# A change to a kernel

A Trainium2 kernel in raw Bass. Each change is traced through the code before it is run; then its result is given, and at the end why.

## The inputs

From the reference program:

~~~python
D_MODEL = 1024
BATCH = 1
SEQ = 512
DEPTH = 1
CHUNK = 64
N_MIXERS = 3
N_LAYERS_A = len(range(0, DEPTH, N_MIXERS))
N_LAYERS_B = len(range(1, DEPTH, N_MIXERS))
N_LAYERS_C = len(range(2, DEPTH, N_MIXERS))
RMS_EPS = 1e-6
D_FF = 4 * D_MODEL
CONV_W = 4
GDN_DK = 128
GDN_DV = 128
GDN_HEADS = D_MODEL // GDN_DK
GDN_QK = GDN_HEADS * GDN_DK
GDN_V = GDN_HEADS * GDN_DV
GDN_CONV_CH = 2 * GDN_QK + GDN_V
GDN_IN = GDN_CONV_CH + GDN_V + 2 * GDN_HEADS
S5_GROUP = 16
S5_GROUPS = D_MODEL // S5_GROUP
S5_STATE = 64
M2_INNER = 2 * D_MODEL
M2_HEAD_DIM = 64
M2_HEADS = M2_INNER // M2_HEAD_DIM
M2_GROUPS = 8
M2_HPG = M2_HEADS // M2_GROUPS
M2_STATE = 128
M2_BC = M2_GROUPS * M2_STATE
M2_CONV_CH = M2_INNER + 2 * M2_BC
M2_IN = M2_INNER + M2_CONV_CH + M2_HEADS
HEAD_DIM = 64
CONV_HEADS = 4
ATTN_HEADS = 8
SGU_HEADS = 4
CONV_W_2 = CONV_HEADS * HEAD_DIM
ATTN_W = ATTN_HEADS * HEAD_DIM
SGU_W = SGU_HEADS * HEAD_DIM
D_MIX = CONV_W_2 + ATTN_W + SGU_W
CONV_WIDTH = 3
def setup_inputs(seed=0):
    out = dict(first_inputs(seed))
    for name, value in second_inputs(seed + 1).items():
        if name != "x":
            out[name + "_2"] = value
    return out
def setup_inputs(seed=0):
    import zlib
    import numpy as np
    out = dict(_drawn_inputs(seed))
    spreads = {}
    factors = {'norm_mlp_g': 2.73,
     'gdn_o_norm_g': 3.709,
     'q_norm_g_2': 5.472,
     'k_norm_g_2': 7.43,
     'sgu_norm_g_2': 6.456,
     'sgu_b_2': 4.743,
     'norm3_g_2': 35.703}
    for name, (base, spread) in spreads.items():
        noise = np.random.default_rng([zlib.crc32(name.encode()), seed]).standard_normal(out[name].shape)
        drawn = base * np.exp(spread * noise) if base else spread * noise
        out[name] = __import__('jax').numpy.asarray(drawn.astype(out[name].dtype))
    for name, factor in factors.items():
        out[name] = (out[name] * factor).astype(out[name].dtype)
    return out
~~~

## The kernel

This version passes the check below. Parts that the changes do not touch are left out, as marked.

~~~python
from contextlib import ExitStack
import numpy as np
import concourse.bass as bass
from concourse import mybir
ACT = mybir.ActivationFunctionType
ALU = mybir.AluOpType
F32 = mybir.dt.float32
F32R = mybir.dt.float32r
P = 128
T = 512
D = 1024
KT = D // P
H = 8
C = T // P
# ... lines 15 to 17 left out
PAIRS = 4
TAPS = 4
HD = 64
# ... lines 21 to 27 left out
U_CONV = U_ATT + 4 * PAIRS
U_OUT2 = U_CONV + 6
U_FF2 = U_OUT2 + KT
U_GATE = U_FF2 + 16 * FF_GROUPS
U_END = U_GATE + KT
PC = {}
_n = 0
for _name, _width in (("mix_g", 8), ("mlp_g", 8), ("fin_g", 8), ("n1_g", 8), ("n2_g", 8), ("n3_g", 8),
                      ("conv_w", 96), ("conv2_w", 6), ("onorm_g", 1), ("q_g", 1), ("k_g", 1),
                      ("sgu_g", 2), ("a_log", 8), ("dt_b", 8)):
    PC[_name] = (_n, _n + _width)
    _n += _width
NPAR = _n
ZAT = ((0, 0, 0), (1, 0, T), (2, 0, 2 * T), (1, 3 * P, T + 3 * P))
ZBANK = ((0, T), (T, T), (2 * T, 2 * P))
ZW = 2 * T + 2 * P
CST = 1280
class Unit:
    def __init__(self, const, reg=0, per=0):
        if isinstance(reg, int):
            const, reg, per = const + reg * per, 0, 0
        assert per % 4 == 0
        self.const, self.reg, self.per = const, reg, per
    def plus(self, n):
        return Unit(self.const + n, self.reg, self.per)
    def number(self, n=0):
        return self.const + n if self.per == 0 else self.reg * self.per + (self.const + n)
    def half(self, n=0):
        return self.const // 2 + n if self.per == 0 else self.reg * (self.per // 2) + (self.const // 2 + n)
    def known_below(self, n):
        return self.per == 0 and self.const < n
def build(nc, a, out):
    ctx = ExitStack()
    with ctx:
        def sb(name, shape, dt=F32):
            return ctx.enter_context(nc.sbuf_tensor(name, shape, dt))
        def bank(name):
            return ctx.enter_context(nc.psum_tensor(name, [P, T], F32))
        def sem(name):
            return ctx.enter_context(nc.semaphore(name))
        h = sb("h", [P, KT, T])
        xh, xl = sb("xh", [P, KT, T], F32R), sb("xl", [P, KT, T], F32R)
        yh, yl = sb("yh", [P, KT, T], F32R), sb("yl", [P, KT, T], F32R)
# ... lines 71 to 76 left out
        xpad = sb("xpad", [P, T + 4])
        work = sb("work", [P, 29 * T])
        ident, ones, tri = keep[:, 0:P], keep[:, P:2 * P], keep[:, 2 * P:3 * P]
        def W(n, m=1):
            return work[:, n * T:(n + m) * T]
        def ch(ap, c):
            return ap[:, c * P:(c + 1) * P]
        def c3(ap):
            return ap.rearrange("p (c t) -> p c t", c=C)
        def ch5(ap, n):
            return ap[:, n * T:(n + 1) * T]
        def tc(table, c):
            return tcur[:, table * C + c:table * C + c + 1]
        def level_mask(n):
            s = 1 << n
            m = cst[:, n * HD:(n + 1) * HD].rearrange("p (g s) -> p g s", s=s)
            return m.unsqueeze(1).broadcast_to([P, C, HD // s, s])
        def chunk_halves(ap, n, second):
            return ap.rearrange("p (c g two s) -> p c g two s", c=C, two=2, s=1 << n)[:, :, :, second, :]
        def packed(ap, n):
            return ap[:, 0:C * HD].rearrange("p (c g s) -> p c g s", c=C, s=1 << n)
# ... lines 98 to 108 left out
        Ti, TT, Xs, kb, kd, vb = W(16), W(17), W(18), W(19), W(20), W(21)
        nw, qd, vn, eg, osq, yb = W(22), W(23), W(24), W(25), W(26), W(27)
        S = W(28)[:, 0:P]
# ... lines 112 to 119 left out
        ps = [bank(f"ps{n}") for n in range(6)]
        proj = nc.dram_tensor("proj", (P, KT, T), F32, kind="Internal").ap()
# ... lines 122 to 155 left out
        vt_mm, vt_d, z_d, abs_d, ez_d, lz_d, sp_d = (sem("v2_transposed"), sem("v2_copied"), sem("scores_ready"),
                                                    sem("abs_scores"), sem("exp_scores"), sem("ln_scores"),
                                                    sem("softplus_done"))
        lw_d, aw_d, av_d, ah_d, al_d = (sem("log_weights"), sem("weights_ready"), sem("attended"),
                                        sem("attended_hi"), sem("attended_lo"))
        qk_sq, qk_sum, qk_ln, qk_rs, qk_n = (sem("qk2_squared"), sem("qk2_sums"), sem("qk2_ln"), sem("qk2_rstd"),
                                             sem("qk2_normed"))
# ... lines 163 to 169 left out
        qr, kr, qs, ks = W(0), W(1), W(2), W(3)
        qn, kn, vr, vt = W(4), W(5), W(6), W(7)
        uv = W(8, 4)
        az, spz = W(12, 3)[:, 0:ZW], W(15, 3)[:, 0:ZW]
        aw = [W(18, 3)[:, 0:ZW], W(26, 3)[:, 0:ZW]]
        tscale = W(22)
        conv_in = [W(n) for n in (23, 24, 25, 6, 26, 27)]
        sq2, sum2, rf, r1 = W(20), W(19), W(18), W(17)
        ph, pl = yh[:, 0:2, :], yl[:, 0:2, :]
        praw = W(12, 2).rearrange("p (k t) -> p k t", k=2)
        stage = [W(8, 4), W(12, 4)]
        pp = W(4, 8)
        pp3 = pp.rearrange("p (k t) -> p k t", t=T)
# ... lines 183 to 188 stand in the diff
        blk = ch(cst, 3)
        wsT, bsT = cst[:, 4 * P:8 * P], cst[:, 8 * P:10 * P]
        block = ctx.enter_context(nc.Block())
        def exists(u):
            return u.per != 0 or u.const < U_END
        def load_unit(sp, n, b):
            if not isinstance(n, int) or n >= 2:
                sp.wait_ge(lo_done, n - 1)
            sp.dma_start(raw[b][:].unsqueeze(1), a["weights"][:, bass.ds(n, 1), :]).then_inc(w_in[b], 16)
        def load_units(sp, first, last):
            with sp.Fori(first // 2, last // 2) as n:
                for b in range(2):
                    load_unit(sp, n * 2 + b, b)
# ... lines 202 to 207 left out
        def split_hi(act, u):
# ... lines 209 to 211 left out
            nc.scalar.activation(slot(u)[0][:], raw[u.const % 2][:], ACT.Copy).then_inc(hi_done, 1)
        def split_lo(dve, u):
# ... lines 214 to 216 left out
            hi, lo = slot(u)
            nc.vector.tensor_tensor(lo[:], raw[u.const % 2][:], hi[:].bitcast(F32), ALU.subtract).then_inc(lo_done, 1)
# ... lines 219 to 222 left out
        def unit_steps(pe, u, mh, ml, gate=None, order=range(KT), freed=None):
# ... lines 224 to 228 left out
            for n, k in enumerate(order):
                if gate is not None:
                    gate(k)
                hi, lo = ch(whi, k), ch(wlo, k)
                nc.tensor.matmul(dst[:], hi, mh[:, k, :], start=(n == 0), stop=False)
                nc.tensor.matmul(dst[:], hi, ml[:, k, :], start=False, stop=False)
# ... lines 235 to 240 left out
        def run_unit(pe, u, mh, ml, gate=None, order=range(KT), freed=None):
            for _ in unit_steps(pe, u, mh, ml, gate, order, freed):
                pass
        @block.sync
        def _(sp):
# ... lines 246 to 254 left out
            sp.dma_start(cst[:, 0:6 * HD], a["levels"]).then_inc(s_cst, 16)
# ... lines 256 to 271 left out
        def pe_gate_steps(pe):
            def mm():
                pe.wait_ge(g_dve, 1)
                for k in range(KT):
                    hi, lo = wh[3][:, k * 16:(k + 1) * 16], wl[3][:, k * 16:(k + 1) * 16]
                    nc.tensor.matmul(ps[1][0:16, :], hi, xh[:, k, :], start=(k == 0), stop=False)
                    nc.tensor.matmul(ps[1][0:16, :], hi, xl[:, k, :], start=False, stop=False)
                    last = nc.tensor.matmul(ps[1][0:16, :], lo, xh[:, k, :], start=False, stop=(k == KT - 1))
                last.then_inc(g_pe, 1)
            def tr():
                pe.wait_ge(g_dve, 2)
                for c in range(C):
                    last = nc.tensor.transpose(ps[2][:, c * 16:(c + 1) * 16], ch(W(22), c)[0:16, :], ident[0:16, 0:16])
# ... lines 285 to 289 left out
            def row():
                pe.wait_ge(g_dve, 8)
                nc.tensor.transpose(ps[4][0:64, 0:P], tabs[:, 0:64], ident).then_inc(g_pe, 1)
            return [mm, tr, cum, row]
        def pe_ktr(pe, h):
            pe.wait_ge(k_silu, h + 1)
            for c in range(C):
                last = nc.tensor.transpose(ch(ps[2], c), ch(kc, c), ident)
            last.then_inc(ktr_d, 1)
        def pe_kk(pe, h):
            for c in range(C):
                last = nc.tensor.matmul(ch(ps[0], c), ch(kc, c), ch(kc, c), start=True, stop=True)
            last.then_inc(kk_d, 1)
        def pe_qk(pe, h):
            pe.wait_ge(q_silu, h + 1)
            if not isinstance(h, int) or h > 0:
                pe.wait_ge(nw_d, h)
            for c in range(C):
                last = nc.tensor.matmul(ch(ps[1], c), ch(kc, c), ch(qc, c), start=True, stop=True)
# ... lines 309 to 313 left out
        def pe_head_steps(pe, i, project):
            b = i - 1
            past = not isinstance(i, int) or i > 1
            def vtr():
                pe.wait_ge(v_silu, i)
                if past:
                    pe.wait_ge(vn_d, b * 4)
                for c in range(C):
                    last = nc.tensor.transpose(ch(ps[3], c), ch(vc, c), ident)
# ... lines 323 to 325 left out
            def x(n):
                def step():
                    pe.wait_ge(t_d, b * 6 + n)
                    small_tile()
                    for c in range(C):
                        if n < 5:
                            for lo in range(0, P, 32):
                                q = slice(lo, lo + 32)
                                last = nc.tensor.matmul(ch(ps[0], c)[q, q], ch(Lt, c)[q, q], ch(Ti, c)[q, q],
                                                        start=True, stop=True)
                        elif n == 5:
                            for lo in (0, HD):
                                one, two = slice(lo, lo + 32), slice(lo + 32, lo + HD)
                                last = nc.tensor.matmul(ch(ps[0], c)[two, one], ch(Lt, c)[one, two], ch(Ti, c)[one, one],
                                                        start=True, stop=True)
                        else:
                            last = nc.tensor.matmul(ps[0][HD:, c * HD:(c + 1) * HD], ch(Lt, c)[0:HD, HD:],
                                                    ch(Ti, c)[0:HD, 0:HD], start=True, stop=True)
                    last.then_inc(x_d, 1)
                return step
            def tx(n):
                def step():
                    pe.wait_ge(xs_d, b * 6 + n)
                    if n == 1:
                        pe.wait_ge(tt0_d, i)
                        pe.wait_ge(qkd_d, i)
                    else:
                        pe.wait_ge(tt_d, b * 6 + n - 1)
                    if n == 6:
                        pe.wait_ge(ktok_d, i)
                    small_tile()
                    for c in range(C):
                        if n < 5:
                            for lo in range(0, P, 32):
                                q = slice(lo, lo + 32)
                                to = slice(c * HD, (c + 1) * HD) if n == 1 else \
                                    slice(c * HD + lo // 2, c * HD + lo // 2 + 16)
                                last = nc.tensor.matmul(ps[1][q, to], ch(TT0 if n == 1 else TT, c)[q, q], Xs[q, to],
                                                        start=True, stop=True)
                        elif n == 5:
                            for lo in (0, HD):
                                two = slice(lo + 32, lo + HD)
                                to = slice(c * HD + lo // 2, c * HD + lo // 2 + 32)
                                last = nc.tensor.matmul(ps[1][two, to], ch(TT, c)[two, two], Xs[two, to],
                                                        start=True, stop=True)
                        else:
                            last = nc.tensor.matmul(ps[2][0:HD, c * HD:(c + 1) * HD], Xs[HD:, c * HD:(c + 1) * HD],
                                                    ch(TT, c)[HD:, HD:], start=True, stop=True)
                    last.then_inc(tx_d, 1)
                    if n == 2 and past:
                        pe_norm(pe, b)
                return step
            def w():
                pe.wait_ge(tt_d, i * 6)
                for c in range(1, C):
                    last = nc.tensor.matmul(ch(ps[1], c), ch(kb, c), ch(TT, c), start=True, stop=True)
# ... lines 382 to 384 left out
            def v(c):
                def step():
                    if c == 0:
                        pe.wait_ge(vb_d, i)
                    last = nc.tensor.matmul(ch(ps[3], c), ch(TT, c), ch(vb, c), start=True, stop=(c == 0))
                    if c > 0:
                        if c == 1:
                            pe.wait_ge(nw_d, i)
                        pe.wait_ge(s_d, b * 3 + c)
                        last = nc.tensor.matmul(ch(ps[3], c), ch(nw, c), S, start=False, stop=True)
                    last.then_inc(v_d, 1)
                    if c > 0:
                        if c == 1:
                            pe.wait_ge(qd_d, i)
                        nc.tensor.matmul(ch(ps[5], c), S, ch(qd, c), start=True, stop=False)
                    if c == 0 and project:
                        pe_kk(pe, i)
                return step
            def os(c):
                def step():
                    pe.wait_ge(vn_d, b * 4 + c + 1)
                    if c == 0 and past:
                        pe.wait_ge(oln, b)
                        pe.wait_ge(o1_d, b)
                    if c < C - 1:
                        nc.tensor.matmul(ps[4][:, 0:P], ch(kd, c), ch(vn, c), start=True, stop=True).then_inc(su_d, 1)
                    last = nc.tensor.matmul(ch(ps[5], c), ch(vn, c), ch(qkd, c), start=(c == 0), stop=True)
                    if c == C - 1:
                        last.then_inc(o_d, 1)
                    if c == 0 and project:
                        pe_qk(pe, i)
                return step
# ... lines 417 to 426 left out
        def pe_out_steps(pe):
            pe.wait_ge(yl_d, H - 2)
            units = [unit_steps(pe, Unit(U_OUT1 + n), yh, yl) for n in range(5)]
            for unit in units[:2]:
                for _ in range(KT - 2):
# ... lines 432 to 438 left out
            for unit in units[2:]:
                if unit is units[4]:
                    pe.wait_ge(nw_d, H)
                for _ in range(KT - 1):
# ... lines 443 to 445 left out
            for unit in units:
                for _ in unit:
                    pass
            yield
        def pe_gdn(pe, i, head, project, out_steps=None):
# ... lines 451 to 457 left out
            if head:
                fill = FIRST_FILL if isinstance(i, int) and i == 1 else FILL
                if project:
                    for _ in range(fill[0]):
                        next(todo)
                for at, step in enumerate(pe_head_steps(pe, i, project)):
                    step()
                    if project:
                        for _ in range(fill[at + 1]):
                            next(todo)
                    else:
                        for _ in range(LAST_FILL[at]):
                            next(out_steps)
            else:
                gates = dict(zip((8, 12, 17, 21), pe_gate_steps(pe)))
# ... lines 473 to 480 left out
                for _ in todo:
# ... lines 482 to 486 left out
            if project:
                for _ in todo:
# ... lines 489 to 505 left out
                run_unit(pe, u, yh, yl, gate, freed=freed if n == KT - 1 else None)
        def hid_count(base, g):
            return (0 if base == U_FF1 else FF_GROUPS * KT) + g * KT
        def rstd_mm(pe, sums):
            pe.wait_ge(accs_t, sums)
            nc.tensor.matmul(ps[0][:], ones, accb, start=True, stop=True).then_inc(rs_mm, 1)
        accb, rstd = W(27), W(28)
        yl_done = sem("hidden_split")
        hid_sq, hid_h = sem("hidden_squared"), sem("hidden_hi")
        def pe_pair_steps(pe, i):
            b = i - 1
            past = not isinstance(i, int) or i > 1
            def vtok():
                u = Unit(U_ATT - 4 + 2, i, 4)
# ... lines 520 to 542 stand in the diff
                        pe.wait_ge(ready, (b * 2 + n + 1) * 3)
# ... lines 544 to 550 stand in the diff
                                                        skip_group_check=True)
                    last.then_inc(lw_d, 1)
                return step
            def attend():
                pe.wait_ge(aw_d, i * 2)
                pe.wait_ge(vt_d, i)
                if past:
                    pe.wait_ge(al_d, b)
                for kb, (_, _, at) in enumerate(ZAT):
                    for n in range(2):
# ... lines 561 to 573 stand in the diff
            if n == 0:
                pe.wait_ge(p_lo, 1)
            else:
                pe.wait_ge(evac[(u - 1) % 2], (u - 1) // 2 + 1)
            for m in range(4):
                for k in range(2):
                    hi, lo = ch(wh[u % 4], k * 4 + m), ch(wl[u % 4], k * 4 + m)
                    nc.tensor.matmul(ps[2 + m][:], hi, ph[:, k, :], start=(k == 0), stop=False)
# ... lines 582 to 588 stand in the diff
                pe.wait_ge(s_cst, 32)
                def gate(k):
                    pe.wait_ge(xl_done, 2 * KT + k + 1)
                pe_proj(pe, 0)
                pe.wait_ge(accs_t, 2 * KT)
                nc.tensor.matmul(ps[0][:], ones, accb, start=True, stop=True).then_inc(rs2_mm, 1)
                pe.wait_ge(sums2, KT)
                nc.tensor.matmul(ps[1][:], ones, sum2, start=True, stop=True).then_inc(rs2_mm, 1)
                pe_proj(pe, 1)
                run_unit(pe, Unit(U_ATT), xh, xl, gate)
                run_unit(pe, Unit(U_ATT + 1), xh, xl)
                run_unit(pe, Unit(U_ATT + 2), xh, xl)
                pe_qk_sum(pe, i, 0)
                pe_qk_sum(pe, i, 1)
                run_unit(pe, Unit(U_ATT + 3), xh, xl)
                pe.wait_ge(tri_d, 2)
                return
            def units():
                for n in range(4):
                    yield from unit_steps(pe, Unit(U_ATT + n, i, 4), xh, xl)
            todo, done = units(), 0
            for at, step in enumerate(pe_pair_steps(pe, i)):
                step()
# ... lines 612 to 619 stand in the diff
            for t in range(2):
                pe.wait_ge(sg_sq, t + 1)
                nc.tensor.matmul(ps[5 - t][:], blk, (qs, ks)[t], start=True, stop=True).then_inc(sg_sum, 1)
            run_unit(pe, Unit(U_CONV + 4), xh, xl)
            for t in range(2):
                pe.wait_ge(sg_n, t + 1)
                for c in range(C):
                    last = nc.tensor.transpose(ch(ps[t], c), ch((qn, kn)[t], c), ident)
                last.then_inc(sg_tr, 1)
            last_unit = unit_steps(pe, Unit(U_CONV + 5), xh, xl)
            for _ in range(KT // 2):
                next(last_unit)
            pe.wait_ge(al_d, PAIRS)
            pe.wait_ge(sg_w, 1)
            for t in range(2):
                pe.wait_ge(sg_cp[t], 1)
                for c in range(C):
                    for n in range(2):
                        last = nc.tensor.matmul(ps[2 + t][HD * n:HD * (n + 1), c * P:(c + 1) * P],
                                                ch(vtok[t], c)[:, HD * n:HD * (n + 1)], ch(wsT, 2 * t + n),
                                                start=True, stop=True)
                last.then_inc(sg_mm, 1)
            for _ in last_unit:
                pass
        def mixed_gate(k):
            if k < 2:
                nc.tensor.wait_ge(y_lo, (1, 4)[k])
            elif k == 2:
                nc.tensor.wait_ge(al_d, PAIRS)
# ... lines 649 to 658 left out
        def _(pe):
# ... lines 660 to 680 left out
            for unit in firsts:
                for _ in range(4):
                    next(unit)
            for unit in firsts:
                for _ in unit:
# ... lines 686 to 692 left out
        def act_rstd(act, n, src, dst, scale):
# ... lines 694 to 696 left out
            nc.scalar.activation(dst, dst, ACT.Exp, scale=-0.5).then_inc(rst, 1)
        def act_gate_steps(act):
            def s1():
                act.wait_ge(g_dve, 4)
                nc.scalar.activation(small[:, 64:96], small[:, 0:32], ACT.Abs).then_inc(g_act, 1)
                act.wait_ge(g_act, 2)
                nc.scalar.activation(small[:, 64:96], small[:, 64:96], ACT.Exp, scale=-1.0).then_inc(g_act, 1)
                act.wait_ge(g_act, 3)
                nc.scalar.activation(small[:, 64:96], small[:, 64:96], ACT.Ln, bias=1.0).then_inc(g_act, 1)
                nc.scalar.activation(small[:, 128:160], small[:, 32:64], ACT.Exp, scale=-1.0).then_inc(g_act, 1)
                nc.scalar.activation(small[:, 160:168], par[:, PC["a_log"][0]:PC["a_log"][1]], ACT.Exp).then_inc(g_act, 1)
            def s2():
                act.wait_ge(g_dve, 8)
                nc.scalar.activation(tabs[:, 64:96], tabs[:, 0:32], ACT.Exp).then_inc(g_act, 1)
                nc.scalar.activation(tabs[:, 96:160], tabs[:, 96:160], ACT.Exp).then_inc(g_act, 1)
# ... lines 712 to 722 left out
        def act_decay(act, h):
            act.wait_ge(rows_in, h * 32 + 32)
            act.wait_ge(tcg_d, h + 1)
            if not isinstance(h, int) or h > 0:
                act.wait_ge(qkd_d, h)
            for c in range(C):
                ins = nc.scalar.activation(ch(dec, c), ch(grow, c), ACT.Relu, scale=-1.0, bias=tcg[:, c:c + 1])
            ins.then_inc(ua_d, 1)
            act.wait_ge(ua_d, h + 1)
            nc.scalar.activation(dec, dec, ACT.Exp, scale=-1.0).then_inc(dec_d, 1)
        def act_knorm(act, h):
            act.wait_ge(kap_d, h * 3 + 3)
            if not isinstance(h, int) or h > 0:
# ... lines 736 to 738 left out
            nc.scalar.activation(sqk, sqk, ACT.Exp, scale=0.5).then_inc(sk_d, 1)
        def act_onorm(act, i):
# ... lines 741 to 743 left out
            nc.scalar.activation(osq, osq, ACT.Exp, scale=-0.5).then_inc(ors, 1)
        def act_gdn(act, i, head, project):
            b = i - 1
            past = not isinstance(i, int) or i > 1
            def xcopy():
                act.wait_ge(x_d, b * 6 + 6)
                act.wait_ge(tx_d, b * 6 + 5)
                nc.scalar.activation(Xs[HD:, 0:C * HD], ps[0][HD:, 0:C * HD], ACT.Copy).then_inc(xs_d, 1)
            def first_tap(n):
# ... lines 753 to 763 left out
                nc.scalar.activation(buf, xpad[:, 3:3 + T], ACT.Copy, scale=cwc[:, tap:tap + 1]).then_inc(tap3_d, 1)
            def vn_copy(c):
# ... lines 766 to 768 left out
                nc.scalar.activation(ch(vn, c), ch(ps[3], c), ACT.Copy, scale=rhoc[:, c:c + 1]).then_inc(vn_d, 1)
            def silu(buf, tap_steps, done):
                act.wait_ge(conv_st, i * 9 + tap_steps)
                nc.scalar.activation(buf, buf, ACT.Silu).then_inc(done, 1)
            if not head:
# ... lines 774 to 790 left out
                nc.scalar.activation(eg, grow, ACT.Exp).then_inc(eg_d, 1)
# ... lines 792 to 802 left out
            if past:
                act.wait_ge(w_d, b)
                act.wait_ge(su_d, b * 3)
            for c in range(C):
                if c < C - 1:
                    nc.scalar.activation(ch(kd, c), ch(ps[2], c), ACT.Copy, scale=tc(3, c))
                if c > 0:
                    ins = nc.scalar.activation(ch(kb, c), ch(ps[2], c), ACT.Copy, scale=tc(2, c))
            ins.then_inc(ktok_d, 1)
            act.wait_ge(q_silu, i)
            if past:
# ... lines 814 to 819 left out
            if past:
                act.wait_ge(v_d, b * 4)
            for c in range(C):
                ins = nc.scalar.activation(ch(vb, c), ch(ps[3], c), ACT.Copy, scale=bsk[:, c:c + 1])
            ins.then_inc(vb_d, 1)
            if past:
# ... lines 826 to 831 left out
            if past:
# ... lines 833 to 843 left out
            if project:
                act.wait_ge(qd_d, i)
                nc.scalar.activation(eg, grow, ACT.Exp).then_inc(eg_d, 1)
# ... lines 847 to 862 left out
            if past:
# ... lines 864 to 869 left out
        def act_yh(act, i):
            act.wait_ge(yb_d, i)
            nc.scalar.activation(yh[:, bass.ds(i - 1, 1), :], yb.unsqueeze(1), ACT.Copy).then_inc(yh_d, 1)
        def act_nw(act, i):
            act.wait_ge(w_d, i)
            if not isinstance(i, int) or i > 1:
                act.wait_ge(v_d, (i - 1) * 4)
            nc.scalar.activation(nw[:, P:], ps[1][:, P:], ACT.Copy, scale=-1.0).then_inc(nw_d, 1)
        def act_gs(act, i):
            if not isinstance(i, int) or i > 1:
# ... lines 880 to 883 left out
        def act_norm_tile(act, m, b, half, gname):
# ... lines 885 to 887 left out
            nc.scalar.activation(xh[:, m, :], h[:, m, :], ACT.Copy, scale=pc(gname, m)).then_inc(xh_done, 1)
# ... lines 889 to 895 left out
        def act_mlp(act, base, g, first, last, gname):
            for n in range(KT):
# ... lines 898 to 903 left out
                if not isinstance(cnt, int) or cnt > 0:
# ... lines 905 to 907 left out
                nc.scalar.activation(yh[:, n, :], hs, ACT.Copy).then_inc(hid_h, 1)
            for n in range(KT):
# ... lines 910 to 912 left out
                if last and base == U_FF1 and n == KT - 1:
                    act.wait_ge(p_in, 16)
                    act.wait_ge(y_free, 1)
                    nc.scalar.activation(ph, praw, ACT.Copy).then_inc(p_hi, 1)
# ... lines 917 to 919 left out
        def act_rsqrt(act, buf, src, scale, summed, summed_n, ln_sem, rs_sem, n):
            act.wait_ge(summed, summed_n)
            nc.scalar.activation(buf, src, ACT.Ln, scale=scale, bias=EPS).then_inc(ln_sem, 1)
            act.wait_ge(ln_sem, n)
            nc.scalar.activation(buf, buf, ACT.Exp, scale=-0.5).then_inc(rs_sem, 1)
        def act_proj(act, n):
# ... lines 926 to 929 left out
            for m in range(4):
                if m < 3:
                    act.wait_ge(ple_mm, 3 * n + m + 1)
                else:
                    act.wait_ge(unit_done, u + 1)
                nc.scalar.activation(ch5(stage[n], m), ps[2 + m][:], ACT.Copy).then_inc(ple_cp if m < 3 else evac[u % 2], 1)
            act.wait_ge(ple_cp, 3 * n + 3)
            act.wait_ge(evac[u % 2], u // 2 + 1)
            act.dma_start(proj[:, 4 * n:4 * n + 4, :], stage[n].rearrange("p (k t) -> p k t", t=T)).then_inc(pp_out[n], 16)
        def act_att(act, i, head, project):
            b = i - 1
            past = not isinstance(i, int) or i > 1
            normed = not (isinstance(i, int) and i == PAIRS)
# ... lines 943 to 959 stand in the diff
            def weights(n):
                act.wait_ge(lw_d, b * 2 + n + 1)
# ... lines 962 to 968 stand in the diff
                act.wait_ge(evac[u.const % 2], u.half(1))
                if head:
# ... lines 971 to 977 stand in the diff
                act_proj(act, 1)
                hi(0)
                act_rsqrt(act, r1, r1, 1.0 / D, scale_d, 2, ln2, rs2, 2)
                hi(1)
                square(0)
                square(1)
                hi(2)
                rsqrt(0)
                rsqrt(1)
                hi(3)
                act.wait_ge(pp_out[1], 16)
                act.wait_ge(s_cst, 32)
                nc.scalar.activation(yh[:, 7, 0:3 * P], cst[:, 0:3 * P], ACT.Copy).then_inc(tri_d, 1)
                nc.scalar.activation(yh[:, 7, 3 * P:], ident, ACT.Copy).then_inc(tri_d, 1)
                return
            hi(0)
# ... lines 994 to 1014 stand in the diff
                act.wait_ge(evac[u % 2], u // 2 + 1)
                nc.scalar.activation(ch5(uv, t), ch5(uv, t), ACT.Gelu).then_inc(gelu_d, 1)
            for t in range(2):
                act.wait_ge(gelu_d, 3 + t)
                nc.scalar.activation((qs, ks)[t], ch5(uv, 2 + t), ACT.Square).then_inc(sg_sq, 1)
            split_hi(act, Unit(U_CONV + 6))
            act.preload_act_table_set(LN_EXP)
            for t in range(2):
                act_rsqrt(act, (qs, ks)[t], ps[5 - t][:], 1.0 / HD, sg_sum, t + 1, sg_ln, sg_rs, t + 1)
            act.wait_ge(cv, 5)
            nc.scalar.activation(yh[:, 0, :], qr, ACT.Copy).then_inc(y_hi, 1)
            act.wait_ge(sg_tr, 1)
            nc.scalar.activation(vtok[0], ps[0][:], ACT.Copy).then_inc(sg_cp[0], 1)
            split_hi(act, Unit(U_CONV + 7))
            for t in range(2):
                act.wait_ge(sg_y, t + 1)
                nc.scalar.activation(yh[:, 6 + t, :], sgy[t], ACT.Copy).then_inc(y_hi, 1)
            act.wait_ge(cv, 10)
            nc.scalar.activation(yh[:, 1, :], kr, ACT.Copy).then_inc(y_hi, 1)
# ... lines 1034 to 1042 left out
        def _(act):
# ... lines 1044 to 1046 left out
            for k in range(KT):
                if k % 2 == 0:
                    act.wait_ge(s_x[k // 2], 16)
                nc.scalar.activation(xh[:, k, :], h[:, k, :], ACT.Copy, scale=pc("mix_g", k)).then_inc(xh_done, 1)
            act.wait_ge(s_wab, 16)
            nc.scalar.activation(wh[3][:, 0:P], W(21)[:, 0:P], ACT.Copy).then_inc(g_act, 1)
# ... lines 1053 to 1124 left out
        def dve_gdn(dve, i, head, project):
            b = i - 1
            past = not isinstance(i, int) or i > 1
            def take(n):
# ... lines 1129 to 1134 left out
                nc.vector.tensor_tensor(xpad[:, 3:3 + T], acc[u.const % 2][:], xrstd, ALU.mult).then_inc(evac[u.const % 2], 1)
            def take_gate():
                u = Unit(-1, i, 4) if head else Unit(3)
                dve.wait_ge(unit_done, u.number(1))
                if head and past:
                    dve.wait_ge(g_silu, b)
                nc.vector.tensor_tensor(graw, acc[1][:], xrstd, ALU.mult).then_inc(evac[1], 1)
            def conv_steps(n):
# ... lines 1143 to 1147 left out
                for j in (2, 1, 0):
                    if j < 2:
                        dve.wait_ge(conv_st, i * 9 + 3 * n + 2 - j)
                    nc.vector.scalar_tensor_tensor(out=buf, in0=xpad[:, j:j + T], scalar=tap(j), in1=buf,
# ... lines 1152 to 1156 left out
            def upd(n):
                dve.wait_ge(tx_d, b * 6 + n)
                if n == 6:
                    dst = TT.rearrange("p (c t) -> p c t", c=C)[0:HD, :, HD:]
                    src = ps[2][0:HD, 0:C * HD].rearrange("p (c t) -> p c t", c=C)
# ... lines 1162 to 1166 left out
                else:
                    for g in range(2):
                        two = slice(g * HD + 32, (g + 1) * HD)
# ... lines 1170 to 1175 left out
                else:
                    for lo in (0, HD):
# ... lines 1178 to 1200 left out
            def next_lt():
# ... lines 1202 to 1204 left out
                for c in range(C):
                    ins = nc.vector.scalar_tensor_tensor(out=ch(Lt, c), in0=ch(ps[0], c), scalar=rho[:, c:c + 1],
                                                         in1=ch(dbeta, c), op0=ALU.mult, op1=ALU.mult)
                ins.then_inc(lt_d, 1)
            def next_pairs():
# ... lines 1210 to 1213 left out
                eye = ident.rearrange("p (g two) -> p g two", two=2)[:, :, 1:2].unsqueeze(1).broadcast_to([P, C, HD, 1])
# ... lines 1215 to 1218 left out
            if not head:
# ... lines 1220 to 1233 left out
                for _ in q_taps:
# ... lines 1235 to 1246 left out
                for _ in v_taps:
                    pass
                return
            if past:
# ... lines 1251 to 1254 left out
            if past:
# ... lines 1256 to 1259 left out
            if past:
# ... lines 1261 to 1264 left out
            if past:
# ... lines 1266 to 1270 left out
            if past:
                take_gate()
            x_mask(2)
            if past:
# ... lines 1275 to 1284 left out
            if past:
# ... lines 1286 to 1294 left out
            if past:
# ... lines 1296 to 1301 left out
            if past:
# ... lines 1303 to 1385 left out
        def dve_mlp(dve, base, g, first, last, gname):
            for n in range(KT):
# ... lines 1388 to 1394 left out
                if not isinstance(cnt, int) or cnt > 0:
# ... lines 1396 to 1407 left out
                dve_stream_tile(dve, n, u, gname if last else None)
        def dve_take(dve, i, n, dst):
            u = Unit(U_ATT + n, i, 4)
            dve.wait_ge(unit_done, u.number(1))
            nc.vector.tensor_tensor(dst, acc[u.const % 2][:], tscale, ALU.mult).then_inc(evac[u.const % 2], 1)
        def dve_att(dve, i, head, project):
            b = i - 1
            past = not isinstance(i, int) or i > 1
            normed = not (isinstance(i, int) and i == PAIRS)
            def lo(n):
                split_lo(dve, Unit(U_ATT + n + 2, i, 4))
            def softplus(n):
                if n > 0 or past:
# ... lines 1421 to 1427 stand in the diff
                    nc.vector.tensor_tensor(spl[z][:, 0:w], spz[:, at:at + w], sph[z][:, 0:w].bitcast(F32),
                                            ALU.subtract).then_inc(sl_d, 1)
# ... lines 1430 to 1436 stand in the diff
                u = Unit(U_ATT + 3, i, 4)
                dve.wait_ge(unit_done, u.number(1))
                if isinstance(i, int):
                    nc.vector.tensor_tensor(ch5(uv, i), acc[u.const % 2][:], tscale, ALU.mult).then_inc(evac[u.const % 2], 1)
                else:
                    dst = uv.rearrange("p (j t) -> p j t", t=T)[:, bass.ds(i, 1), :]
                    nc.vector.tensor_tensor(dst, acc[u.const % 2][:].unsqueeze(1), tscale.unsqueeze(1), ALU.mult)\
                      .then_inc(evac[u.const % 2], 1)
            if not head:
                split_lo(dve, Unit(U_PLE + 2))
                split_lo(dve, Unit(U_PLE + 3))
                lo(0)
                dve.wait_ge(rs2, 1)
# ... lines 1450 to 1460 left out
                dve_take(dve, i, 2, vr)
# ... lines 1462 to 1472 left out
            dve_take(dve, i, 0, qr if normed else conv_in[0])
            lo(1)
            dve_take(dve, i, 1, kr if normed else conv_in[1])
            softplus(1)
            lo(2)
            if normed:
                normal(0)
                dve.wait_ge(vt_mm, i)
            dve_take(dve, i, 2, vr if normed else conv_in[2])
            if not normed:
                dve_conv(dve, 0)
            lo(3)
            if normed:
# ... lines 1486 to 1494 left out
            nc.vector.tensor_tensor(yl[:, bass.ds(b + 2, 1), :], ps[3][:].unsqueeze(1),
                                    yh[:, bass.ds(b + 2, 1), :].bitcast(F32), ALU.subtract).then_inc(al_d, 1)
        def dve_conv(dve, t):
# ... lines 1498 to 1502 left out
            nc.vector.tensor_tensor(xpad[:, 3:3 + T], ci, hi_, ALU.mult).then_inc(cv, 1)
            dve.wait_ge(cv, 5 * t + 1)
            nc.vector.tensor_scalar(dst, xpad[:, 3:3 + T], pc("conv2_w", 3 * t + 2), None, ALU.mult).then_inc(cv, 1)
            for n, j in enumerate((1, 0)):
                dve.wait_ge(cv, 5 * t + 2 + n)
                nc.vector.scalar_tensor_tensor(out=dst, in0=xpad[:, 1 + j:1 + j + T], scalar=pc("conv2_w", 3 * t + j),
# ... lines 1509 to 1511 left out
        def dve_conv_sgu(dve):
# ... lines 1513 to 1524 left out
            for t in range(2):
                dve.wait_ge(sg_rs, t + 1)
                nc.vector.scalar_tensor_tensor(out=(qn, kn)[t], in0=ch5(uv, 2 + t), scalar=pc("sgu_g", t),
                                               in1=(qs, ks)[t], op0=ALU.mult, op1=ALU.mult).then_inc(sg_n, 1)
# ... lines 1529 to 1531 left out
            nc.vector.tensor_copy(vtok[1], ps[1][:]).then_inc(sg_cp[1], 1)
# ... lines 1533 to 1556 left out
        def _(dve):
# ... lines 1558 to 1569 left out
            nc.vector.tensor_copy(c3(TT0), over_chunks(ident)).then_inc(id_d, 1)
# ... lines 1571 to 1577 left out
            nc.vector.tensor_scalar(par[:, NPAR + KT:NPAR + KT + 1], pc("q_g"), HD ** -0.5, None, ALU.mult)
# ... lines 1579 to 1617 left out
def constants():
# ... lines 1619 to 1621 left out
    for n in range(LEVELS - 1):
        s = 1 << n
        m = (j // (2 * s) == i // (2 * s)) & (j // s % 2 == 0) & (i // s % 2 == 1)
        levels.append(m[:, 1::2] if n == 0 else m.T.reshape(P, -1, 2, s)[:, :, 0].reshape(P, HD))
    levels = np.where(np.concatenate(levels, axis=1), np.float32(-1), np.float32(0))
    second = np.concatenate([np.where(j >= i, -1.0, 0.0), np.full((P, P), -1.0), np.where(i <= j, NEG, 0.0),
                             np.where(j // HD == i // HD, 1.0, 0.0)], axis=1).astype(np.float32)
    return keep, levels, second
def pack(weights):
    def unit(w, col, row=0):
# ... lines 1632 to 1638 left out
    units += [proj[:, n * T:(n + 1) * T].reshape(2, P, T).transpose(1, 0, 2).reshape(P, D) for n in range(2)]
    heads = 2 * HD * PAIRS
# ... lines 1641 to 1653 left out
def launch(x, bacc, run):
    def tiles(v):
        return np.asarray(v).reshape(-1, P).T
# ... lines 1657 to 1667 left out
    sgu_b = np.repeat(x["sgu_b_2"][0].reshape(2, 2, P), HD, axis=1).transpose(1, 0, 2).reshape(P, -1)
    arrays = {
        "xT": x["x"][0].T, "pT": x["p_2"][0, 0].T, "params": params, "keep": keep, "levels": levels,
# ... lines 1671 to 1678 left out
    out = nc.dram_tensor("outT", (D, T), F32, kind="ExternalOutput").ap()
    build(nc, a, out)
    r = run(nc, [{"in_" + k: v for k, v in arrays.items()}], core_ids=[0])
    return np.ascontiguousarray(r.results[0]["outT"].T)[None]
~~~

## The check

Each version is built for the chip and then run in the instruction-level simulator with its race detector on. The run must end, and the outputs must be finite and agree with the reference within bounds. A version can fail by a data race, a semaphore race, a deadlock, NaN or inf, wrong values, a read of memory that it has not written, or a refusal by the build. The simulator fills memory that was never written with NaN and refuses most reads of bytes that still belong to an earlier tile. The race detector takes semaphore waits and drains, with what follows from them, as order. Queue order serves between TensorE's matmuls and transposes, except in the row-tile case below; on another engine it does not order a compute instruction's write after an earlier compute instruction's read, whatever the distance. It also counts as data races, when nothing orders them, two engines on one PSUM bank and 32-partition quadrant, reads included; two matmuls from different row tiles of one tiling mode into one bank and quadrant; and two Pool instructions in which different Q7 cores both read or both write the same 16 partitions, the cores being counted from each operand's start partition. A wait on an engine's compute instruction covers its earlier compute instructions. Most reads of SBUF or PSUM bytes last written under another tensor's name are refused, padding included.

## Change 1, to the kernel above

~~~diff
--- before.py
+++ after.py
@@ -183,6 +183,10 @@
         gz = [W(14), W(15)]
         vtok, sgy = [W(12), W(13)], [W(14), W(15)]
         sg_cp = [sem("sgu_v_copied0"), sem("sgu_v_copied1")]
+        def zps(n, kb, at, w):
+            return ps[3 * n + ZAT[kb][0]][:, at:at + w]
+        def zbank(n, z):
+            return ps[3 * n + z][:, 0:ZBANK[z][1]]
         sph, spl = [yh[:, k, :] for k in (0, 1, 6)], [yl[:, k, :] for k in (0, 1, 6)]
         ntri_r, nones_r, negm_r, ident_r = (ch(yh[:, 7, :], n) for n in range(4))
         sh_d, sl_d, tri_d = sem("softplus_hi"), sem("softplus_lo"), sem("triangle_copied")
@@ -520,23 +524,25 @@
                 pe.wait_ge(evac[u.const % 2], u.half(1))
                 pe.wait_ge(qk_ln, i * 2)
                 for c in range(C):
-                    last = nc.tensor.transpose(ch(ps[4], c), ch(vr, c), ident)
+                    last = nc.tensor.transpose(ch(ps[5], c), ch(vr, c), ident)
                 last.then_inc(vt_mm, 1)
-            def scores(n):
-                rows_ = slice(HD * n, HD * (n + 1))
-                def step():
-                    if n == 0:
-                        pe.wait_ge(qk_n, i * 2)
-                    if n > 0 or past:
-                        pe.wait_ge(aw_d, b * 2 + n)
-                    for kb, (z, at, _) in enumerate(ZAT):
-                        nc.tensor.matmul(ps[z][:, at:at + T - kb * P], ch(kn, kb)[rows_, :], qn[rows_, kb * P:],
+            def scores():
+                pe.wait_ge(qk_n, i * 2)
+                if past:
+                    pe.wait_ge(aw_d, b * 2)
+                    pe.wait_ge(al_d, b)
+                for kb in (0, 1, 3, 2):
+                    if kb == 2:
+                        pe.wait_ge(vt_d, i)
+                    for n in range(2):
+                        rows_ = slice(HD * n, HD * (n + 1))
+                        nc.tensor.matmul(zps(n, kb, ZAT[kb][1], T - kb * P), ch(kn, kb)[rows_, :], qn[rows_, kb * P:],
                                          start=(kb < 3), stop=False, skip_group_check=True)
-                    for kb, (z, at, _) in enumerate(ZAT):
-                        last = nc.tensor.matmul(ps[z][:, at:at + P], ident_r, negm_r, start=False, stop=False,
+                for n in range(2):
+                    for kb in range(C):
+                        last = nc.tensor.matmul(zps(n, kb, ZAT[kb][1], P), ident_r, negm_r, start=False, stop=False,
                                                 skip_group_check=True)
-                    last.then_inc(z_d, 1)
-                return step
+                last.then_inc(z_d, 1)
             def suffix(n):
                 def step():
                     for part, ready in ((sph, sh_d), (spl, sl_d)):
@@ -544,7 +550,7 @@
                         for kb, (z, at, _) in enumerate(ZAT):
                             for k2 in range(kb, C):
                                 z2, at2, _ = ZAT[k2]
-                                last = nc.tensor.matmul(ps[z][:, at + (k2 - kb) * P:at + T - kb * P],
+                                last = nc.tensor.matmul(zps(n, kb, at + (k2 - kb) * P, T - k2 * P),
                                                         ntri_r if k2 == kb else nones_r,
                                                         part[z2][:, at2:at2 + T - k2 * P],
                                                         start=False, stop=(part is spl and k2 == C - 1),
@@ -561,13 +567,13 @@
                         last = nc.tensor.matmul(ps[3][HD * n:HD * (n + 1), kb * P:], ch(vt, kb)[:, HD * n:HD * (n + 1)],
                                                 aw[n][:, at:at + T - kb * P], start=(kb == 0), stop=(kb == C - 1))
                 last.then_inc(av_d, 1)
-            return [vtok, scores(0), suffix(0), scores(1), suffix(1), attend]
+            return [vtok, scores, suffix(0), suffix(1), attend]
         def pe_qk_sum(pe, i, n):
             pe.wait_ge(qk_sq, i * 2 + n + 1)
             if not isinstance(i, int) or i > 0:
                 pe.wait_ge(qk_ln, i * 2)
                 pe.wait_ge(vt_d, i)
-            nc.tensor.matmul(ps[5 - n][:], blk, (qs, ks)[n], start=True, stop=True).then_inc(qk_sum, 1)
+            nc.tensor.matmul(ps[n][:], blk, (qs, ks)[n], start=True, stop=True).then_inc(qk_sum, 1)
         def pe_proj(pe, n):
             u = U_PLE + n
             pe.wait_ge(lo_done, u + 1)
@@ -582,7 +588,8 @@
                     nc.tensor.matmul(ps[2 + m][:], hi, pl[:, k, :], start=False, stop=False)
                     mm = nc.tensor.matmul(ps[2 + m][:], lo, ph[:, k, :], start=False, stop=(k == 1))
                 mm.then_inc(unit_done if m == 3 else ple_mm, 1)
-        ATT_FILL = [0, 10, 3, 10, 3, 6]
+        ATT_FILL = [0, 10, 7, 3, 12]
+        QK_AT = (21, 25)
         def pe_att(pe, i, head, project):
             normed = not (isinstance(i, int) and i == PAIRS)
             if not head:
@@ -612,8 +619,8 @@
                 for _ in range(ATT_FILL[at]):
                     next(todo)
                     done += 1
-                    if normed and done in (16, 24):
-                        pe_qk_sum(pe, i, done // 8 - 2)
+                    if normed and done in QK_AT:
+                        pe_qk_sum(pe, i, QK_AT.index(done))
             for _ in todo:
                 pass
         def pe_conv_sgu(pe):
@@ -943,17 +950,19 @@
             def hi(n):
                 split_hi(act, Unit(U_ATT + n + 2, i, 4))
             def soft(n):
-                act.wait_ge(z_d, b * 2 + n + 1)
+                act.wait_ge(z_d, i)
                 if n > 0 or past:
                     act.wait_ge(sp_d, (b * 2 + n) * 3)
                 for z, (at, w) in enumerate(ZBANK):
-                    last = nc.scalar.activation(az[:, at:at + w], ps[z][:, 0:w], ACT.Abs)
+                    last = nc.scalar.activation(az[:, at:at + w], zbank(n, z), ACT.Abs)
                 last.then_inc(abs_d, 1)
                 act.wait_ge(abs_d, b * 2 + n + 1)
                 nc.scalar.activation(az, az, ACT.Exp, scale=-1.0).then_inc(ez_d, 1)
                 act.wait_ge(ez_d, b * 2 + n + 1)
                 for at, w in ZBANK:
                     nc.scalar.activation(az[:, at:at + w], az[:, at:at + w], ACT.Ln, bias=1.0).then_inc(lz_d, 1)
+                if n > 0 or past:
+                    act.wait_ge(lw_d, b * 2 + n)
                 for z, (at, w) in enumerate(ZBANK):
                     act.wait_ge(sp_d, (b * 2 + n) * 3 + z + 1)
                     nc.scalar.activation(sph[z][:, 0:w], spz[:, at:at + w], ACT.Copy).then_inc(sh_d, 1)
@@ -962,7 +971,7 @@
                 if past:
                     act.wait_ge(av_d, b)
                 for z, (at, w) in enumerate(ZBANK):
-                    last = nc.scalar.activation(aw[n][:, at:at + w], ps[z][:, 0:w], ACT.Exp)
+                    last = nc.scalar.activation(aw[n][:, at:at + w], zbank(n, z), ACT.Exp)
                 last.then_inc(aw_d, 1)
             def square(n):
                 u = Unit(U_ATT + n, i, 4)
@@ -971,7 +980,7 @@
                     act.wait_ge(qk_n, i * 2)
                 nc.scalar.activation((qs, ks)[n], (qr, kr)[n], ACT.Square).then_inc(qk_sq, 1)
             def rsqrt(n):
-                act_rsqrt(act, (qs, ks)[n], ps[5 - n][:], 1.0 / HD, qk_sum, i * 2 + n + 1, qk_ln, qk_rs, i * 2 + n + 1)
+                act_rsqrt(act, (qs, ks)[n], ps[n][:], 1.0 / HD, qk_sum, i * 2 + n + 1, qk_ln, qk_rs, i * 2 + n + 1)
             if not head:
                 act_proj(act, 0)
                 act_rsqrt(act, rf, ps[0][:], 1.0 / D, rs2_mm, 1, ln2, rs2, 1)
@@ -994,21 +1003,21 @@
             act.wait_ge(vt_mm, i)
             if past:
                 act.wait_ge(av_d, b)
-            nc.scalar.activation(vt, ps[4][:], ACT.Copy).then_inc(vt_d, 1)
+            nc.scalar.activation(vt, ps[5][:], ACT.Copy).then_inc(vt_d, 1)
             soft(0)
             hi(1)
+            soft(1)
             weights(0)
             if normed:
                 square(0)
-            soft(1)
-            if normed:
                 square(1)
-                rsqrt(0)
             hi(2)
             weights(1)
             if normed:
+                rsqrt(0)
+            hi(3)
+            if normed:
                 rsqrt(1)
-            hi(3)
         def act_conv_sgu(act):
             for t in range(4):
                 u = U_ATT + 4 * PAIRS - 1
@@ -1421,7 +1430,7 @@
                     dve.wait_ge(sl_d, (b * 2 + n) * 3)
                 for z, (at, w) in enumerate(ZBANK):
                     dve.wait_ge(lz_d, (b * 2 + n) * 3 + z + 1)
-                    nc.vector.scalar_tensor_tensor(out=spz[:, at:at + w], in0=ps[z][:, 0:w], scalar=0.0,
+                    nc.vector.scalar_tensor_tensor(out=spz[:, at:at + w], in0=zbank(n, z), scalar=0.0,
                                                    in1=az[:, at:at + w], op0=ALU.max, op1=ALU.add).then_inc(sp_d, 1)
                 for z, (at, w) in enumerate(ZBANK):
                     dve.wait_ge(sh_d, (b * 2 + n) * 3 + z + 1)
@@ -1430,7 +1439,7 @@
             def normal(n):
                 dve.wait_ge(qk_rs, i * 2 + n + 1)
                 if head:
-                    dve.wait_ge(z_d, i * 2)
+                    dve.wait_ge(z_d, i)
                 nc.vector.scalar_tensor_tensor(out=(qn, kn)[n], in0=(qr, kr)[n], scalar=pc(("q_g8", "k_g")[n]),
                                                in1=(qs, ks)[n], op0=ALU.mult, op1=ALU.mult).then_inc(qk_n, 1)
             def gating():
~~~

### Trace

1. The hunks in order.
 - New helpers: `zps`/`zbank` map head n to banks `ps[3n..3n+2]`.
 - `vtok` transposes into ps5 instead of ps4. The two `scores(n)` steps merge into one `scores`, with waits on `qk_n`, `aw_d`, `al_d`, `vt_d` and one `z_d` increment per pair.
 - `suffix` addresses through `zps`. The step list drops to five.
 - `pe_qk_sum` writes `ps[n]`. `ATT_FILL` becomes [0,10,7,3,12] and `QK_AT` (21,25).
 - ACT: `soft` waits `z_d` i, gains `lw_d` b*2+n, and reads `zbank`. `weights` reads `zbank`, `rsqrt` reads `ps[n]`, vt copies from ps5. Order is now soft(0), hi(1), soft(1), weights(0), square(0), square(1), hi(2), weights(1), rsqrt(0), hi(3), rsqrt(1).
 - DVE: `softplus` reads `zbank`; `normal` waits `z_d` i.

2. Shapes. ZAT gives kb 0: bank 3n, columns 0:512; kb 1: bank 3n+1, 0:384; kb 2: bank 3n+2, 0:256; kb 3: bank 3n+1, 384:512. In `suffix`, `zps(n, kb, at + (k2 - kb) * P, T - k2 * P)` ends at at+512-kb*128, as the removed slice did. For kb 1, k2 3 that is columns 256:384 against a right side of width 128. Highest bank is ps5 of six, so no index leaves the list.

3. Accumulation bits. Is bank 1 or 4 cleared twice? The loop order 0, 1, 3, 2 issues kb 1 with start, then kb 3 with `start=(kb < 3)` false onto disjoint columns. The Trainium skill's PSUM page says a start clears the whole bank's bits and a later matmul without it overwrites where they are clear. So kb 3 overwrites, and the mask matmuls then add. Kb 2 starts ps2 and ps5, which hold nothing else that is live. Correct.

4. Row tiles. Heads 0 and 1 use rows 0:64 and 64:128, now interleaved. Do both reach one bank? n=0 writes ps0..2 and n=1 writes ps3..5, so never. The mask and suffix matmuls use all 128 rows, a different tiling mode.

5. Bank ownership before `scores`. Pair 1: ps2..5 were last read by `act_proj(act, 1)`, and ps0/ps1 by the two rsqrts of i=0. `pe.wait_ge(qk_n, i * 2)` = 2 follows `normal`, which follows `qk_rs`, and those ACT instructions come after `act_proj`. Pair 2: ps3 holds pair 1's attended result, whose last printed reader is the DVE subtraction into `yl` incrementing `al_d`; the new `pe.wait_ge(al_d, b)` covers it. Its `ah_d` producer is left out, but that subtraction reads the hi part, so `al_d` comes after it. ps5 holds the transposes of vr; `if kb == 2: pe.wait_ge(vt_d, i)` precedes either kb-2 matmul. For `vtok` itself, ps5 was read by weights(1) of the previous pair, and `attend` on PE already waited `aw_d` i*2. Every earlier reader is covered.

6. `pe_qk_sum` into ps0/ps1. Could weights(0) still be reading? `qk_sq` i*2+n+1 comes from `square`, which ACT runs after weights(0), and a wait on it covers earlier compute instructions of that engine. DVE's softplus reads of ps0 come before `sp_d`, then `sh_d`, suffix(0) and `lw_d`. At i=0, ps0 was read by ACT's first rsqrt. The reader of ps1 is left out, but `square` waits `evac` from DVE's take, and the rsqrt of r1 waits `scale_d` 2, so that side looks ordered. No conflict found.

7. Single buffers across heads: the removed scores(1) step used to order sph behind suffix(0), so is that order lost? `act.wait_ge(lw_d, b * 2 + n)` sits before the `sph` copies: for pair 1 head 1 it is 1 = suffix(0) done; for pair 2 head 0 it is 2 = suffix(1) of pair 1. DVE's read of sph precedes `sl_d`, which suffix waits on. `spl` is written only after `sh_d`, so it inherits the order. `az` is rewritten by Abs after `sp_d` (b*2+n)*3. `spz` is rewritten by DVE after `sl_d`, and softplus(0) had already waited all three `sh_d`. All four buffers are protected.

8. Concurrent bank reads: Abs of head 1 on ps3..5 runs beside DVE on ps0..2 at most. DVE's softplus(1) waits `lz_d`, issued after Abs has finished, and weights(1) waits `lw_d` b*2+2, behind those DVE reads. weights(0) on ps0..2 beside suffix(1) on ps3..5 is disjoint.

9. Deadlock, run by hand. PE: vtok, scores, 10 steps (unit 0 done, unit 1 begun), suffix(0), 7 more (17), suffix(1), 3 more (20), attend, 12 (32 = 4 units of 8). softplus(1) sits behind `dve_take(dve, i, 1, ...)`, needing unit 1 finished: step 17 has passed its 16 steps, so it is before suffix(1), which needs softplus(1). Step 17 opens unit 2, needing hi(0)/lo(0) and the evacuation of unit 0, which DVE does before softplus(1). DVE's `lo(1)` needs hi(1), which ACT runs before soft(1). soft(1) needs `lw_d` from suffix(0), not anything later. No cycle so far.

10. Tail of the pair. ACT's square(1) needs take(1), already reached; hi(2) feeds lo(2). weights(1) needs suffix(1); attend needs `aw_d` i*2; step 21 issues the first sum, so rsqrt(0) proceeds, then normal(0), take(2). `lo(3)` needs hi(3), which ACT puts before rsqrt(1). PE step 25 opens unit 3, which needs hi(1), lo(1) and take(1), all earlier; then the second sum needs only square(1). `al_d` of the pair needs `av_d` and nothing of the next pair, so the earlier wait in `scores` resolves. In pair 4, `normed` is false; sums and squares drop out on both sides together.

11. Counts of `z_d`: one increment per pair, and the printed waits `soft` and `normal` both became i. At pair 1 `normal` waits 1, meaning qn and kn were read by both heads. Lines of the convolution and SGU parts are left out; whether one waits on `z_d` cannot be seen.

12. After the last pair: `pe_conv_sgu` writes ps5 and ps4 after `sg_sq`, which ACT issues after weights(1). The transposes into ps0/ps1 wait `sg_n`, and ps2/ps3 wait `al_d` PAIRS. Each bank is free by then.

13. Weighing. No fault follows from the printed lines. The riskiest new access is head 1's sph copy over head 0's operand, closed by `act.wait_ge(lw_d, b * 2 + n)`; next is scores into ps3 and ps5, closed by `al_d` and `vt_d`. The remaining risk lies in unprinted waits. The forecast is that the version passes.

Verdict before the run: it passes the check (chance of passing: 84 in 100).

### Result

The version passed the check.

## Why change 1 passed

A near version failed with a data race:

~~~text
PsumBankConflict: PSUM bank conflict (core 0): PE WRITE(ps2) and the earlier PE WRITE(ps2) both use PSUM bank 4, partitions 0-31, and nothing orders them: the earlier instruction is PE instruction #4194 and engine PE is only synchronized with PE instructions through #4165. PSUM collision: two Tensor Engine matmuls from different row tiles (stationary operands at SBUF partitions 0 and 64, tiling mode 64x128) write the same PSUM bank quadrant (partitions 0-127 and 0-127) without ordering. The PE array runs different row tiles of one tiling mode concurrently; on trn2 this is NRT error 1004 (PSUM_COLLISION) at 4 or more fp32 columns per matmul and silently wrong sums at 1-2 columns.
[cut]
~~~

From that version to this one (the hunks that bear on the fault; 5 others are left out):

~~~diff
--- before.py
+++ after.py
@@ -42,5 +42,4 @@
 ZBANK = ((0, T), (T, T), (2 * T, 2 * P))
 ZW = 2 * T + 2 * P
-ZBANKS = ((0, 1, 2), (3, 4, 2))
 CST = 1280
 class Unit:
@@ -186,9 +185,7 @@
         sg_cp = [sem("sgu_v_copied0"), sem("sgu_v_copied1")]
         def zps(n, kb, at, w):
-            z = ZAT[kb][0]
-            at += 2 * P if (n, z) == (1, 2) else 0
-            return ps[ZBANKS[n][z]][:, at:at + w]
+            return ps[3 * n + ZAT[kb][0]][:, at:at + w]
         def zbank(n, z):
-            return ps[ZBANKS[n][z]][:, 0:T] if z < 2 else ps[2][:, 2 * P * n:2 * P * (n + 1)]
+            return ps[3 * n + z][:, 0:ZBANK[z][1]]
         sph, spl = [yh[:, k, :] for k in (0, 1, 6)], [yl[:, k, :] for k in (0, 1, 6)]
         ntri_r, nones_r, negm_r, ident_r = (ch(yh[:, 7, :], n) for n in range(4))
@@ -535,9 +532,11 @@
                     pe.wait_ge(aw_d, b * 2)
                     pe.wait_ge(al_d, b)
-                for turn in zip((2, 0, 1, 3), (0, 1, 3, 2)):
-                    for n, kb in enumerate(turn):
-                        at, rows_ = ZAT[kb][1], slice(HD * n, HD * (n + 1))
-                        nc.tensor.matmul(zps(n, kb, at, T - kb * P), ch(kn, kb)[rows_, :], qn[rows_, kb * P:],
-                                         start=(kb < 2 or (kb == 2 and n == 0)), stop=False, skip_group_check=True)
+                for kb in (0, 1, 3, 2):
+                    if kb == 2:
+                        pe.wait_ge(vt_d, i)
+                    for n in range(2):
+                        rows_ = slice(HD * n, HD * (n + 1))
+                        nc.tensor.matmul(zps(n, kb, ZAT[kb][1], T - kb * P), ch(kn, kb)[rows_, :], qn[rows_, kb * P:],
+                                         start=(kb < 3), stop=False, skip_group_check=True)
                 for n in range(2):
                     for kb in range(C):
~~~

The easiest break is in `scores`. It interleaves head 0, on stationary rows 0:64, with head 1, on rows 64:128, as TensorE matmuls with no wait that orders one head's against the other's.

The line that keeps this right is `return ps[3 * n + ZAT[kb][0]][:, at:at + w]`. Head 0 gets ps0 to ps2 and head 1 gets ps3 to ps5, so two row tiles never share a bank.

The near version had `ZBANKS = ((0, 1, 2), (3, 4, 2))`. Both heads' kb 2 scores went to ps2, head 1 shifted by `2 * P` columns. Disjoint columns do not help, since the conflict is per bank and quadrant.

In its order, `zip((2, 0, 1, 3), (0, 1, 3, 2))`, head 0's kb 2 is the first of eight matmuls and head 1's is the last, with no wait among them. The message names two writes of ps2 from row tiles at partitions 0 and 64 in mode 64x128, unordered after #4165. These two are likely the pair.

The rule stands in the check, the message and the Trainium skill's PSUM page: queue order is not enough across row tiles.

Giving head 1 ps5 adds a need: vr's transposes lie there until copied. `pe.wait_ge(vt_d, i)` before kb 2 covers it, and the sums moved to ps0 and ps1.

The trace in hindsight. The forecast was right. Step 4 decided it: separate banks per head across row tiles. Step 5 closed ps5.

Step 9 is false in "soft(1) needs `lw_d` from suffix(0), not anything later". soft(1) also waits `sp_d` up to (b*2+1)*3+3, which is 6 in pair 1. That comes from softplus(1), behind `dve_take(dve, i, 1, ...)`, whose unit ends in the fill after suffix(0). There is still no cycle.

Step 10 is false in "the second sum needs only square(1)". `pe_qk_sum` also waits `qk_ln` i*2 and `vt_d` i, both met earlier.

Steps 5, 6 and 11 leaned on left-out lines (the `ah_d` producer, ps1's reader, other `z_d` waits), and step 9 on eight yields per unit. The pass settles those doubts for the simulator; the chip was not run.

To carry over. When a change interleaves matmuls whose stationary operands start at different partitions, such as 0 and 64, check that no two row tiles of one tiling mode write one PSUM bank and quadrant with nothing to order them, whatever the columns. Then check that the bank given to the second tile has been drained first.
